# A change to a kernel

A Trainium2 kernel in Tile for eight cores. Each change is traced through the code before it is run; then its result is given, and at the end why.

## The inputs

From the reference program:

~~~python
D_MODEL = 1024
BATCH = 1
SEQ = 256
DEPTH = 2
CHUNK = 64
Q_BLOCK = 128
ROPE_THETA = 500000.0
EPS = 1e-6
A_HEADS = 4
A_HEAD_DIM = 128
A_ROT = A_HEAD_DIM // 4
IDX_HEADS = 8
IDX_DIM = 64
IDX_ROT = IDX_DIM // 4
TOPK_MAX = 256
B_HEADS = 4
B_NOPE = 128
B_ROPE = 64
B_V = 128
B_Q_RANK = 256
B_KV_RANK = 128
C_HEADS = 4
C_HEAD_DIM = 128
C_LEFT_CHUNKS = 8
C_BAND = (C_LEFT_CHUNKS + 1) * CHUNK
REL_CLIP = 128
N_BRANCH = 3
A_QW = A_HEADS * A_HEAD_DIM
B_OUT = B_HEADS * B_V
C_W = C_HEADS * C_HEAD_DIM
IN_SIZES = (A_QW, A_HEAD_DIM, A_HEAD_DIM, IDX_HEADS * IDX_DIM, IDX_DIM, IDX_HEADS,
            B_Q_RANK, B_KV_RANK, B_ROPE, C_W, C_W, C_W, N_BRANCH * D_MODEL)
N_IN = (A_QW + 2 * A_HEAD_DIM + IDX_HEADS * IDX_DIM + IDX_DIM + IDX_HEADS
        + B_Q_RANK + B_KV_RANK + B_ROPE + 3 * C_W + N_BRANCH * D_MODEL)
N_GROUPS = 4
EXPERTS_PER_GROUP = 8
N_EXPERTS = N_GROUPS * EXPERTS_PER_GROUP
TOP_K_EXPERT = 2
D_EXPERT = 256
_drawn_inputs = setup_float32
def setup_float32(seed: int = 0) -> dict:
    key = jax.random.key(0)
    ks = jax.random.split(key, 24)
    L = DEPTH
    f32 = jnp.float32
    def nrm(k, shape, fan):
        return jax.random.normal(k, shape, f32) * (fan ** -0.5)
    def gain(k, shape):
        return 1.0 + 0.05 * jax.random.normal(k, shape, f32)
    return {
        "x": jax.random.normal(ks[0], (BATCH, SEQ, D_MODEL), f32),
        "attn_norm_g": gain(ks[1], (L, D_MODEL)),
        "w_in": nrm(ks[2], (L, D_MODEL, N_IN), D_MODEL),
        "b_q_norm_g": gain(ks[3], (L, B_Q_RANK)),
        "b_w_uq": nrm(ks[4], (L, B_Q_RANK, B_HEADS * (B_NOPE + B_ROPE)), B_Q_RANK),
        "b_kv_norm_g": gain(ks[5], (L, B_KV_RANK)),
        "b_w_ukv": nrm(ks[6], (L, B_KV_RANK, B_HEADS * (B_NOPE + B_V)), B_KV_RANK),
        "c_rel_bias": 0.2 * jax.random.normal(ks[7], (L, C_HEADS, 2 * REL_CLIP + 1), f32),
        "w_proj_a": nrm(ks[8], (L, A_QW, D_MODEL), A_QW),
        "w_proj_b": nrm(ks[9], (L, B_OUT, D_MODEL), B_OUT),
        "w_proj_c": nrm(ks[10], (L, C_W, D_MODEL), C_W),
        "w_out": nrm(ks[11], (L, D_MODEL, D_MODEL), D_MODEL),
        "ffn_norm_g": gain(ks[12], (L, D_MODEL)),
        "w_group": nrm(ks[13], (L, D_MODEL, N_GROUPS), D_MODEL),
        "b_group": 0.01 * jax.random.normal(ks[14], (L, N_GROUPS), f32),
        "w_router": nrm(ks[15], (L, D_MODEL, N_EXPERTS), D_MODEL),
        "b_router": 0.01 * jax.random.normal(ks[16], (L, N_EXPERTS), f32),
        "w_gate": nrm(ks[17], (L, N_EXPERTS, D_MODEL, D_EXPERT), D_MODEL),
        "w_up": nrm(ks[18], (L, N_EXPERTS, D_MODEL, D_EXPERT), D_MODEL),
        "w_down": nrm(ks[19], (L, N_EXPERTS, D_EXPERT, D_MODEL), D_EXPERT),
        "final_norm_g": gain(ks[20], (D_MODEL,)),
    }
def setup_float32(seed=0):
    import zlib
    import numpy as np
    out = dict(_drawn_inputs(seed))
    spreads = {}
    factors = {'b_q_norm_g': 4.706, 'b_group': 2.835}
    for name, (base, spread) in spreads.items():
        noise = np.random.default_rng([zlib.crc32(name.encode()), seed]).standard_normal(out[name].shape)
        drawn = base * np.exp(spread * noise) if base else spread * noise
        out[name] = __import__('jax').numpy.asarray(drawn.astype(out[name].dtype))
    for name, factor in factors.items():
        out[name] = (out[name] * factor).astype(out[name].dtype)
    return out
def setup_inputs():
    return {k: jnp.asarray(v).astype(jnp.bfloat16) for k, v in setup_float32(0).items()}
~~~

## The kernel

This version passes the check below. Parts that the changes do not touch are left out, as marked.

~~~python
import numpy as np
import ml_dtypes
import concourse.bass as bass
from concourse import mybir
BF = mybir.dt.bfloat16
F32 = mybir.dt.float32
AF = mybir.ActivationFunctionType
OP = mybir.AluOpType
AX = mybir.AxisListType
RG = [list(range(8))]
NEG = -1e30
REPL = -3e38
# ... lines 13 to 34 left out
def _tables(period, rot):
# ... lines 36 to 38 left out
    S = np.zeros((128, 256), np.float32)
    R = np.zeros((128, 128), np.float32)
    for b in range(0, 128, period):
        for d in range(rot):
            C[b + d] = c[:, d % h]
            S[b + d] = s[:, d % h]
            if d < h:
                R[b + d + h, b + d] = -1.0
            else:
                R[b + d - h, b + d] = 1.0
    return C, S, R
def _const_tables():
    CA, SA, RA = _tables(128, 32)
    CI, SI, RI = _tables(64, 16)
    CB, SB, RB = _tables(64, 64)
# ... lines 54 to 67 left out
    for c in range(8):
# ... lines 69 to 72 left out
        o = slice(32 * c, 32 * c + 32)
        hs = slice(128 * hf, 128 * hf + 128)
# ... lines 75 to 78 left out
def kernel(tc, ins, outs):
# ... lines 80 to 87 left out
    PE, V, S, G, SY = nc.tensor, nc.vector, nc.scalar, nc.gpsimd, nc.sync
    from contextlib import ExitStack
    with ExitStack() as es:
        cp = es.enter_context(tc.sbuf_pool(name="consts", bufs=1))
        wp = es.enter_context(tc.sbuf_pool(name="weights", bufs=1))
        ap = es.enter_context(tc.sbuf_pool(name="acts", bufs=1))
        sp = es.enter_context(tc.sbuf_pool(name="small", bufs=2))
        pp = es.enter_context(tc.psum_pool(name="ps", bufs=8))
        def ps(dt=F32, n=512):
            return pp.tile([128, n], dt, name="ps", tag="ps")
        pid_s = SY.partition_id()
        pid_t = PE.partition_id()
        half_t = pid_t % 2
        pid_v = V.partition_id()
        mhalf = cp.tile([128, 2], F32, name="mhalf")
        G.memset(mhalf[:], -0.5)
# ... lines 104 to 122 left out
        def gain_tile(src, nm):
            g = cp.tile([128, 256], BF, name=nm)
            v = src.rearrange("(q f) -> q f", q=4)
            dma(out=g[:], in_=v.unsqueeze(0).broadcast_to([32, 4, 256]) if hasattr(v, "broadcast_to") else v)
            return g
        perf = cp.tile([128, 448], F32, name="perf")
        dma(out=perf[:], in_=perf_d[bass.ds(pid_s, 1)].rearrange("o p c -> (o p) c"))
# ... lines 130 to 137 left out
        W = [dict(), dict()]
        def load_attn_a(l):
# ... lines 140 to 144 left out
            wb = wp.tile([128, 8, 448], BF, name="wb", tag="wb")
            for a in (0, 4):
                dma(out=wb[:, a : a + 4, :], in_=src[:, a : a + 4, 1352:1800])
# ... lines 148 to 150 left out
            w.update(wa=wa, wb=wb, gqk=gqk)
        def load_attn_b(l):
            w = W[l]
            src = ins["w_in"][l].rearrange("(k p) c -> p k c", p=128)
            uq = wp.tile([128, 2, 192], BF, name="uq", tag="uq")
            dma(out=uq[:], in_=ins["b_w_uq"][l].rearrange("(k p) c -> p k c", p=128))
            ukv = wp.tile([128, 256], BF, name="ukv", tag="ukv")
            dma(out=ukv[:], in_=ins["b_w_ukv"][l])
            wc = wp.tile([128, 8, 3, 128], BF, name="wc", tag="wc")
            for j in range(3):
                dma(out=wc[:, :, j, :], in_=src[:, :, bass.ds(head_s * 128 + (1800 + 512 * j), 128)])
            wgl = wp.tile([128, 8, 3, 128], BF, name="wgl", tag="wgl")
            for j in range(3):
                dma(out=wgl[:, :, j, :], in_=src[:, :, bass.ds(pid_s * 128 + (3336 + 1024 * j), 128)])
            wpr = wp.tile([128, 3, 4, 128], BF, name="wpr", tag="wpr")
            for j, n in enumerate(("w_proj_a", "w_proj_b", "w_proj_c")):
                dma(out=wpr[:, j], in_=ins[n][l].rearrange("(h p) c -> p h c", p=128))
            wo = wp.tile([128, 1024], BF, name="wo", tag="wo")
            dma(out=wo[:], in_=ins["w_out"][l])
            w.update(uq=uq, ukv=ukv, wc=wc, wgl=wgl, wpr=wpr, wo=wo)
        def load_router(l):
# ... lines 172 to 176 left out
            dma(out=rb[:, 0:4], in_=ins["b_group"][l].unsqueeze(0).broadcast_to([32, 4]))
            dma(out=rb[:, 4:36], in_=ins["b_router"][l].unsqueeze(0).broadcast_to([32, 32]))
# ... lines 179 to 181 left out
        def load_moe(l):
            w = W[l]
            w["wg"], w["wu"], w["wd"] = [], [], []
            for e in range(4):
                g = wp.tile([128, 8, 256], BF, name="wg%d%d" % (l, e))
                dma(out=g[:], in_=ins["w_gate"][l, e].rearrange("(k p) c -> p k c", p=128))
                u = wp.tile([128, 8, 256], BF, name="wu%d%d" % (l, e), tag="wu%d%d" % (l if e < 3 else 0, e))
                dma(out=u[:], in_=ins["w_up"][l, e].rearrange("(k p) c -> p k c", p=128))
                w["wg"].append(g)
                w["wu"].append(u)
            for e in range(4):
                d = wp.tile([128, 2, 1024], BF, name="wd%d%d" % (l, e), tag="wd%d" % e)
                dma(out=d[:], in_=ins["w_down"][l, e].rearrange("(k p) c -> p k c", p=128))
                w["wd"].append(d)
# ... lines 196 to 199 left out
        dma(out=per[:], in_=per_d[bass.ds(pid_s, 1)].rearrange("o p c -> (o p) c"))
# ... lines 201 to 203 left out
        for l in range(2):
# ... lines 205 to 207 left out
            dma(out=ext_d[l, 384:512].unsqueeze(1), in_=rel[:, 256:257].broadcast_to([128, 1]))
# ... lines 209 to 211 left out
        for l in range(2):
            for jt in range(2):
                a = ext_d[l, bass.ds(half_s * 128 + jt * 128, 255)]
                a = bass.AP(a.tensor, a.offset, [[1, 128], [1, 128]])
# ... lines 216 to 224 left out
        ident, RI, RA, sel4, RB = (early[:, 128 * j : 128 * j + 128] for j in range(5))
# ... lines 226 to 230 left out
        cBo, sBo = perf[:, 128:160], perf[:, 160:192]
# ... lines 232 to 235 left out
        V.tensor_copy(identf[:], ident)
# ... lines 237 to 239 left out
        G.tensor_copy(RIf[:], RI)
        RAf = cp.tile([128, 128], F32, name="RAf")
        G.tensor_copy(RAf[:], RA)
        RBf = cp.tile([128, 128], F32, name="RBf")
        G.tensor_copy(RBf[:], RB)
        sel4f = cp.tile([128, 128], F32, name="sel4f")
        G.tensor_copy(sel4f[:], sel4)
        onesf = cp.tile([128, 128], F32, name="onesf")
        G.memset(onesf[:], 1.0)
        ones = cp.tile([128, 128], BF, name="ones")
        G.memset(ones[:], 1.0)
        mean = cp.tile([128, 2], F32, name="mean")
        G.memset(mean[:, 0:1], 1.0 / 256)
        G.memset(mean[:, 1:2], 1.0 / 128)
        eps = cp.tile([128, 1], F32, name="eps")
        G.memset(eps[:], 1e-6)
        def rms_scale(x):
            junk = sp.tile([128, 256], BF, name="junk", tag="junk")
            ss = sp.tile([128, 1], F32, name="ss", tag="ss")
# ... lines 259 to 261 left out
            v = sp.tile([128, 1], F32, name="v", tag="v")
            V.tensor_scalar(v[:], p[:, 0:1], 1.0 / 1024, 1e-6, OP.mult, OP.add)
            r = sp.tile([128, 1], F32, name="r", tag="r")
            G.tensor_tensor(r[:], v[:], mhalf[:, 0:1], OP.pow)
            return r
        def token_rms(pT):
            xsq = ap.tile([128, 256], BF, name="xsq")
            S.activation(xsq[:], pT[:, 0:256], AF.Square)
            p = ps()
            for b in range(2):
                for q in range(4):
                    PE.matmul(p[0:32, 0:1], lhsT=xsq[:, 128 * b + q : 128 * b + 128 : 4], rhs=ones[:, 0:1], start=b + q == 0, stop=b * q == 3)
            v = sp.tile([32, 1], F32, name="v32", tag="v32")
            V.tensor_scalar(v[:], p[0:32, 0:1], 1.0 / 1024, 1e-6, OP.mult, OP.add)
            r = sp.tile([32, 1], F32, name="r32", tag="r32")
            G.tensor_tensor(r[:], v[:], mhalf[0:32, 0:1], OP.pow)
            return r
        def x_transposed(rp):
            pT = ps()
            for b in range(2):
                o = pT[:, 128 * b : 128 * b + 128]
                PE.matmul(o, lhsT=x_own[:, 128 * b : 128 * b + 128], rhs=identf[:], start=True, stop=rp is None)
                if rp is not None:
                    for j in range(8):
                        PE.matmul(o, lhsT=rp[:, j, 128 * b : 128 * b + 128], rhs=ident, start=False, stop=j == 7)
            return pT
        def add_own(rp):
            pa = ps()
            for j in range(8):
# ... lines 291 to 298 stand in the diff
            def send(self, pairs):
                sem = self.cc.sems[self.at]
                self.at += 1
                n = 0
                for o, i, kw in pairs:
                    n += self.cc.remote_dma_broadcast_einops(o, i, remote_sem=sem, **kw)
                return sem, n, [o for o, _, _ in pairs]
            def recv(self, sent_):
                sem, n, bufs = sent_
                self.cc.wait_inc(sem, n, acquire=bufs)
            def close(self):
                self.cm.__exit__(None, None, None)
        def smax(sps, scale):
            m = sp.tile([128, 1], F32, name="m", tag="m")
            V.tensor_reduce(m[:], sps, axis=AX.X, op=OP.max)
            nm = sp.tile([128, 1], F32, name="nm", tag="nm")
            V.tensor_scalar(nm[:], m[:], -scale, None, OP.mult)
            ef = ap.tile([128, 256], F32, name="ef", tag="ef", bufs=2)
            z = sp.tile([128, 1], F32, name="z", tag="z")
            S.activation(ef[:], sps, AF.Exp, bias=nm[:], scale=scale, accum_out=z[:])
            return ef, z
        def snorm(efz, act):
            ef, z = efz
            rz = sp.tile([128, 1], F32, name="rz", tag="rz")
            V.reciprocal(rz[:], z[:])
            e = ap.tile([128, 256], BF, name="e", tag="e", bufs=2)
            if act:
                S.activation(e[:], ef[:], AF.Copy, scale=rz[:])
            else:
                V.tensor_scalar(e[:], ef[:], rz[:], None, OP.mult)
            return e
        def sav(e, v_sb, dst, act):
            pt = ps(BF)
            for j in range(2):
                PE.transpose(pt[:, 128 * j : 128 * j + 128], e[:, 128 * j : 128 * j + 128], ident)
            et = ap.tile([128, 256], BF, name="et", tag="et", bufs=2)
            if act:
                S.activation(et[:], pt[:, 0:256], AF.Copy)
            else:
                V.tensor_copy(et[:], pt[:, 0:256])
            po = ps()
            for j in range(2):
                PE.matmul(po[:, 0:128], lhsT=v_sb[:, j, :], rhs=et[:, 128 * j : 128 * j + 128], start=j == 0, stop=j == 1)
# ... lines 342 to 350 stand in the diff
            w = W[l]
# ... lines 352 to 361 stand in the diff
                            gaT[l][:].rearrange("p (q b) -> p q b", b=2).unsqueeze(3).broadcast_to([128, 4, 2, 32]), OP.mult)
            hTo = ap.tile([128, 2, 8, 32], BF, name="hTo")
            S.activation(hTo[:, 0], xg[:], AF.Copy)
            V.tensor_tensor(hTo[:, 1], xg[:], hTo[:, 0], OP.subtract)
            r32 = token_rms(pT)
            def own(p, j, src, c, rows=slice(0, 128)):
                for k in range(8):
                    PE.matmul(p[rows, 64 * j : 64 * j + 64], lhsT=src[:, k, c : c + rows.stop - rows.start], rhs=hTo[:, :, k, :], start=k == 0, stop=k == 7)
            def fold(x, p, n, parts=128):
                V.tensor_reduce(x, p[:parts, 0 : 64 * n].rearrange("p (j e t) -> p j t e", j=n, e=2), axis=AX.X, op=OP.add)
            pm = ps()
            own(pm, 0, wa, 1280, slice(0, 64))
            own(pm, 0, wa, 1280, slice(64, 128))
            own(pm, 1, wa, 512)
            rd0 = sp.tile([32, 32], F32, name="rd0", tag="rd0")
            V.tensor_scalar(rd0[:], identf[0:32, 0:32], r32[:], None, OP.mult)
            prb = ps()
            PE.matmul(prb[:, 0:32], lhsT=onesf[0:32, :], rhs=rd0[:], start=True, stop=True)
            rbs = ap.tile([128, 32], F32, name="rbs")
            S.activation(rbs[:], prb[:, 0:32], AF.Copy)
            own(pm, 2, wa, 640)
            tabs = ap.tile([128, 4, 32], F32, name="tabs")
            V.tensor_tensor(tabs[:], perf[:, 0:128].rearrange("p (j t) -> p j t", j=4), rbs[:].unsqueeze(1).broadcast_to([128, 4, 32]), OP.mult)
# ... lines 385 to 387 left out
            for i_, rot in enumerate((RIf, RAf)):
                PE.matmul(pr[:, 32 * i_ : 32 * i_ + 32], lhsT=rot[:], rhs=xk[:, i_, :], start=True, stop=True)
            msa = ap.tile([128, 3, 32], F32, name="msa")
            k1 = ap.tile([128, 2, 32], F32, name="k1")
            V.tensor_tensor(k1[:], xk[:], tabs[:, 0:2], OP.mult)
            xv = ap.tile([128, 1, 32], F32, name="xv")
            V.tensor_reduce(xv[:, 0, :], pm[:, 128:192].rearrange("p (e t) -> p t e", e=2), axis=AX.X, op=OP.add)
            k2 = ap.tile([128, 2, 32], F32, name="k2")
            V.tensor_tensor(k2[:], pr[:, 0:64].rearrange("p (j t) -> p j t", j=2), tabs[:, 2:4], OP.mult)
            V.tensor_tensor(msa[:, 2, :], xv[:, 0, :], rbs[:], OP.mult)
            V.tensor_tensor(msa[:, 0:2, :], k1[:], k2[:], OP.add)
            e_a = X.send([(mra[:], msa[:], dict(repeat="R p j t -> S p j (R t)"))])
            hb = ap.tile([128, 8, 32], BF, name="hb")
            G.tensor_tensor(hb[:], xg[:], rbs[:].unsqueeze(1).broadcast_to([128, 8, 32]), OP.mult)
            e_h = X.send([(hT[:], hb[:], dict(repeat="R p k t -> S p k (R t)"))])
            X.recv(e_a)
            X.recv(e_h)
            pq = ps()
            for j in range(4):
                own(pq, j, wa, 768 + 128 * j)
            for j in range(4):
                own(pq, 4 + j, wa, 128 * j)
            xq = ap.tile([128, 2, 4, 32], F32, name="xq")
            fold(xq[:].rearrange("p g j t -> p (g j) t"), pq, 8)
# ... lines 412 to 417 stand in the diff
            for i_, rot in enumerate((RIf, RAf)):
                PE.matmul(pr[:, 128 * i_ : 128 * i_ + 128], lhsT=rot[:], rhs=cl(xq[:, i_]), start=True, stop=True)
            pw2 = ps()
            PE.matmul(pw2[:, 0:8], lhsT=sel4f[0:32, :], rhs=iwo[:], start=True, stop=True)
            q1 = ap.tile([128, 2, 4, 32], F32, name="q1", tag="q1w")
            bt = lambda t: t.unsqueeze(2).broadcast_to([128, 2, 4, 32])
            V.tensor_tensor(q1[:], xq[:], bt(tabs[:, 0:2]), OP.mult)
            q2 = ap.tile([128, 2, 4, 32], F32, name="q2")
            V.tensor_tensor(q2[:], pr[:, 0:256].rearrange("p (g j t) -> p g j t", g=2, j=4), bt(tabs[:, 2:4]), OP.mult)
            qT = ap.tile([128, 2, 4, 32], F32, name="qT")
            V.tensor_tensor(qT[:], q1[:], q2[:], OP.add)
            iqT = qT[:, 0]
            aqT = cl(qT[:, 1])
            iw8 = sp.tile([128, 2, 4], F32, name="iw8", tag="iw8")
# ... lines 432 to 443 stand in the diff
            S.activation(xr0[:], pc[0:64, 96:128], AF.Copy)
            xc = ap.tile([128, 3, 32], F32, name="xc")
            G.tensor_tensor(xc[:], xc0[:], rbs[:].unsqueeze(1).broadcast_to([128, 3, 32]), OP.mult)
            xr = ap.tile([64, 32], F32, name="xr")
            G.tensor_tensor(xr[:], xr0[:], rbs[0:64], OP.mult)
            sqc = ap.tile([128, 3, 32], F32, name="sqc")
            S.activation(sqc[:], xc[:], AF.Square)
            rel = ap.tile([128, 2, 256], F32, name="relw", tag="relwy")
            for s in range(2):
                pi = ps()
                for h4 in range(4):
                    hh = 4 * s + h4
                    b0 = 64 * (hh % 2)
                    PE.matmul(pi[32 * h4 : 32 * h4 + 32, 0:256], lhsT=iqT[b0 : b0 + 64, hh // 2, :],
                              rhs=mra[b0 : b0 + 64, 0, :], start=True, stop=True)
                V.tensor_scalar(rel[:, s, :], pi[:, 0:256], 0.0, iw2[:, s : s + 1], OP.max, OP.mult)
            pl = ps()
            PE.matmul(pl[:, 0:256], lhsT=aqT, rhs=mra[:, 1, :], start=True, stop=False)
            psc = ps()
            PE.matmul(psc[:, 0:256], lhsT=sel4f[:], rhs=rel[:, 0, :], start=True, stop=False)
            PE.matmul(psc[:, 0:256], lhsT=ident, rhs=maskA, start=False, stop=False)
            PE.matmul(psc[:, 0:256], lhsT=sel4f[:], rhs=rel[:, 1, :], start=False, stop=True)
            work = ap.tile([128, 256], F32, name="work", tag="q1w")
            cur = [psc[:, 0:256]]
            def rounds(n):
                for it in range(n):
                    m8 = sp.tile([128, 8], F32, name="m8", tag="m8")
# ... lines 471 to 476 left out
            PE.matmul(pss[0:32, 0:1], lhsT=sqc[:, 1, :], rhs=mean[:, 0:1], start=False, stop=True)
            PE.matmul(pss[0:32, 1:2], lhsT=sqc[:, 2, :], rhs=mean[:, 1:2], start=True, stop=True)
            prk = ps()
            PE.matmul(prk[0:64, 0:32], lhsT=RBf[0:64, 0:64], rhs=xr[:], start=True, stop=True)
            vq = sp.tile([32, 2], F32, name="vq", tag="vq")
            S.activation(vq[:], pss[0:32, 0:2], AF.Identity, bias=eps[0:32, :])
            rq = sp.tile([32, 2], F32, name="rq", tag="rq")
            G.tensor_tensor(rq[:], vq[:], mhalf[0:32, :], OP.pow)
            rd = ap.tile([32, 2, 32], F32, name="rd")
            for j in range(2):
                G.tensor_scalar(rd[:, j, :], identf[0:32, 0:32], rq[:, j : j + 1], None, OP.mult)
            xrp = ap.tile([64, 32], F32, name="xrp")
            S.activation(xrp[:], prk[0:64, 0:32], AF.Copy)
            hTh = hT[:, :, bass.ds(half_t * 128, 128)]
            wc = w["wc"]
            pcq = ps()
            for k in range(8):
                PE.matmul(pcq[:, 0:128], lhsT=wc[:, k, 0, :], rhs=hTh[:, k, :], start=k == 0, stop=k == 7)
            cq = ap.tile([128, 128], F32, name="cq")
            S.activation(cq[:], pcq[:, 0:128], AF.Copy, scale=128.0 ** -0.5)
            prd = ps()
            PE.matmul(prd[:, 0:64], lhsT=onesf[0:32, :], rhs=cl(rd[:]), start=True, stop=True)
            rbc = ap.tile([128, 2, 32], F32, name="rbc")
# ... lines 500 to 513 stand in the diff
            ck = ap.tile([128, 256], F32, name="ck")
            S.activation(ck[:], pk[:, 0:256], AF.Copy)
            pv = ps()
            for tt in range(2):
                for k in range(8):
                    PE.matmul(pv[:, 128 * tt : 128 * tt + 128], lhsT=hT[:, k, 128 * tt : 128 * tt + 128], rhs=wc[:, k, 2, :], start=k == 0, stop=k == 7)
            cv = ap.tile([128, 2, 128], BF, name="cv")
            S.activation(cv[:].rearrange("p a b -> p (a b)"), pv[:, 0:256], AF.Copy)
            plc = ps()
            PE.matmul(plc[:, 0:256], lhsT=cq[:], rhs=ck[:], start=True, stop=False)
            PE.matmul(plc[:, 0:256], lhsT=ident, rhs=maskB, start=False, stop=False)
            PE.matmul(plc[:, 128:256], lhsT=rel_t[l][:, 0, :], rhs=anti, start=False, stop=False)
            PE.matmul(plc[:, 0:128], lhsT=rel_t[l][:, 1, :], rhs=anti, start=False, stop=True)
            rounds(1)
# ... lines 528 to 537 stand in the diff
            av = ap.tile([128, 2, 128], BF, name="av")
            S.activation(av[:].rearrange("p a b -> p (a b)"), pvt[:, 0:256], AF.Copy)
            gt = ap.tile([128, 3, 256], F32, name="gt")
            def gate(j):
                pg = ps()
# ... lines 543 to 561 stand in the diff
            PE.matmul(pqr[0:64, 0:128], lhsT=RBf[0:64, 0:64], rhs=xqr[:], start=True, stop=True)
            r1 = ap.tile([64, 128], F32, name="r1")
            G.tensor_tensor(r1[:], xqr[:], cBh[0:64], OP.mult)
            xqs = ap.tile([64, 128], F32, name="xqs")
            S.activation(xqs[:], pqr[0:64, 0:128], AF.Copy)
            G.tensor_tensor(xqs[:], xqs[:], sBh[0:64], OP.mult)
            qr = ap.tile([64, 128], F32, name="qr")
            G.tensor_tensor(qr[:], r1[:], xqs[:], OP.add)
            rounds(1)
            ec = snorm(efc, True)
            rounds(1)
            oall = ap.tile([128, 3, 128], BF, name="oall")
# ... lines 574 to 599 stand in the diff
            if l == 0:
                G.tensor_copy(blk4f[:], blk4)
                G.tensor_copy(exp4f[:], exp4[0:32, :])
# ... lines 603 to 614 stand in the diff
                        rhs = oTa[:, :, 32 * h : 32 * h + 32]
                    else:
# ... lines 617 to 630 stand in the diff
            r32 = token_rms(pT)
            add_own(rp1)
            prt = ps()
            PE.matmul(prt[:, 0:1], lhsT=exp4f[:], rhs=r32[:], start=True, stop=True)
            rtq = sp.tile([128, 1], F32, name="rtq", tag="rtq")
            V.tensor_copy(rtq[:], prt[:, 0:1])
            plg = ps()
            for k in range(8):
# ... lines 639 to 645 stand in the diff
            V.tensor_reduce(gm[:], lg[:, 0:4], axis=AX.X, op=OP.max)
            ngm = sp.tile([32, 1], F32, name="ngm", tag="ngm")
            V.tensor_scalar(ngm[:], gm[:], -1.0, None, OP.mult)
            eg = sp.tile([32, 4], F32, name="eg", tag="eg")
            zg = sp.tile([32, 1], F32, name="zg", tag="zg")
            S.activation(eg[:], lg[:, 0:4], AF.Exp, bias=ngm[:], accum_out=zg[:])
            ohm = sp.tile([32, 4], F32, name="ohm", tag="ohm")
            V.tensor_scalar(ohm[:], lg[:, 0:4], gm[:], NEG, OP.is_lt, OP.mult)
            lem = sp.tile([32, 32], F32, name="lem", tag="lem")
            V.tensor_tensor(lem[:].rearrange("p (g e) -> p g e", g=4), lg[:, 4:36].rearrange("p (g e) -> p g e", g=4),
                            ohm[:].unsqueeze(2).broadcast_to([32, 4, 8]), OP.add)
            m8 = sp.tile([32, 8], F32, name="m8r", tag="m8r")
            V.max(m8[:], lem[:])
            nm1 = sp.tile([32, 1], F32, name="nm1", tag="nm1")
            V.tensor_scalar(nm1[:], m8[:, 0:1], -1.0, None, OP.mult)
            e2 = sp.tile([32, 1], F32, name="e2", tag="e2")
            S.activation(e2[:], m8[:, 1:2], AF.Exp, bias=nm1[:])
            ee = sp.tile([32, 32], F32, name="ee", tag="ee")
            S.activation(ee[:], lem[:], AF.Exp, bias=nm1[:])
            den = sp.tile([32, 1], F32, name="den", tag="den")
            V.scalar_tensor_tensor(den[:], e2[:], 1.0, zg[:], OP.add, OP.mult)
            rden = sp.tile([32, 1], F32, name="rden", tag="rden")
            V.reciprocal(rden[:], den[:])
            cmb = sp.tile([32, 32], F32, name="cmb", tag="cmb")
# ... lines 670 to 690 stand in the diff
            V.tensor_tensor(gm_[:], pos[:].unsqueeze(2).broadcast_to([128, 8, CAP]), iota.unsqueeze(1).broadcast_to([128, 8, CAP]), OP.is_equal)
            gw = ap.tile([128, 8, CAP], BF, name="gw")
            G.tensor_tensor(gw[:], gm_[:], c4[:].rearrange("p u e -> p (u e)").unsqueeze(2).broadcast_to([128, 8, CAP]), OP.mult)
# ... lines 694 to 738 stand in the diff
                    po = ps()
                    PE.matmul(po[:], lhsT=gwT[:, u, :], rhs=y[:, 512 * n : 512 * n + 512], start=True, stop=True)
                    if n == 0:
# ... lines 742 to 752 stand in the diff
        V.scalar_tensor_tensor(fo[:], x_own[:], r[:], g_fin[:], OP.mult, OP.mult)
        F.recv(F.send([(fa[:], fo[:], dict(repeat="R p f -> S p R f"))]))
        F.close()
        SY.dma_start(out=out[0].rearrange("(r t) (q f) -> (t q) r f", r=8, q=4), in_=fa[:])
~~~

## The check

Each version is built for the chip and then run in the instruction-level simulator with its race detector on. The run must end, and the outputs must be finite and agree with the reference within bounds. A version can fail by a data race, a semaphore race, a deadlock, NaN or inf, wrong values, a read of memory that it has not written, or a refusal by the build. The simulator fills memory that was never written with NaN and refuses most reads of bytes that still belong to an earlier tile. Tile gives a tile its slot at its first write; tiles of one tag take their slots in the order in which the code first writes them, while other ready work may be reordered; a deadlock over slots is found when the kernel is built. The race detector takes semaphore waits and drains, with what follows from them, as order. Queue order serves between TensorE's matmuls and transposes, except in the row-tile case below; on another engine it does not order a compute instruction's write after an earlier compute instruction's read, whatever the distance. It also counts as data races, when nothing orders them, two engines on one PSUM bank and 32-partition quadrant, reads included; two matmuls from different row tiles of one tiling mode into one bank and quadrant; and two Pool instructions in which different Q7 cores both read or both write the same 16 partitions, the cores being counted from each operand's start partition. A wait on an engine's compute instruction covers its earlier compute instructions. Most reads of SBUF or PSUM bytes last written under another tensor's name are refused, padding included.

## Change 1, to the kernel above

~~~diff
--- before.py
+++ after.py
@@ -291,8 +291,8 @@
                 PE.matmul(pa[:, 0:256], lhsT=ident, rhs=rp[:, j, :], start=j == 0, stop=j == 7)
             V.tensor_tensor(x_own[:], pa[:, 0:256], x_own[:], OP.add)
         class Phase:
-            def __init__(self, stream, bufs):
-                self.cm = tc.collective(replica_groups=RG, shared_outs=bufs, sems=len(bufs), stream=stream)
+            def __init__(self, stream, bufs, sems):
+                self.cm = tc.collective(replica_groups=RG, shared_outs=bufs, sems=sems, stream=stream)
                 self.cc = self.cm.__enter__()
                 self.inc = {}
                 self.at = 0
@@ -342,9 +342,7 @@
             S.activation(dst, po[:, 0:128], AF.Copy)
         ET = mybir.EngineType
         es.enter_context(tc.manual_schedule(engines={ET.PE, ET.DVE, ET.Activation, ET.SP, ET.Pool}))
-        ET = mybir.EngineType
-        es.enter_context(tc.manual_schedule(engines={ET.PE, ET.DVE, ET.Activation, ET.SP, ET.Pool}))
-        A2A = dict(rearrange="R (S j) (u f) -> S (j u) R f", sizes={"u": 8, "f": 256})
+        A2A = dict(rearrange="R (S j) (u f) -> S (j u) R f", sizes={"u": 4, "f": 256})
         cl = lambda t: t.rearrange("p j t -> p (j t)")
         rp_prev = None
         for l in range(2):
@@ -352,10 +350,11 @@
             wa, wb = w["wa"], w["wb"]
             hT = ap.tile([128, 8, 256], BF, name="hT", tag="fa")
             mra = ap.tile([128, 3, 256], F32, name="mra")
-            mrb = ap.tile([128, 4, 256], F32, name="mrb")
+            mrb = ap.tile([128, 6, 256], BF, name="mrb")
+            mrk = ap.tile([64, 256], F32, name="mrk")
             oTc = ap.tile([128, 8, 256], BF, name="oTc", tag="oTpart")
             oTa = ap.tile([128, 8, 128], BF, name="oTa")
-            X = Phase("x", [hT[:], mra[:], mrb[:], oTc[:], oTa[:]])
+            X = Phase("x", [hT[:], mra[:], mrb[:], mrk[:], oTc[:], oTa[:]], 5)
             pT = x_transposed(rp_prev)
             xg = ap.tile([128, 8, 32], F32, name="xg", tag="xgh")
             V.tensor_tensor(xg[:].rearrange("p (q b) t -> p q b t", b=2), pT[:, 0:256].rearrange("p (b t q) -> p q b t", b=2, q=4),
@@ -412,6 +411,14 @@
             pw = ps()
             for k in range(16):
                 PE.matmul(pw[0:32, 0:8], lhsT=hTo[:, k // 8, k % 8, :], rhs=wa[:, k % 8, 1344:1352], start=k == 0, stop=k == 15)
+            pc = ps()
+            def latent(j):
+                rows = slice(0, 128 if j < 3 else 64)
+                for e in range(2):
+                    for k in range(8):
+                        PE.matmul(pc[rows, 32 * j : 32 * j + 32], lhsT=wb[:, k, 128 * j : 128 * j + rows.stop], rhs=hTo[:, e, k, :], start=k + e == 0, stop=k * e == 7)
+            latent(0)
+            latent(1)
             iwo = sp.tile([32, 8], F32, name="iwo", tag="iwo")
             S.activation(iwo[:], pw[0:32, 0:8], AF.Copy)
             pr = ps()
@@ -432,12 +439,8 @@
             V.tensor_tensor(iw8[:], pw2[:, 0:8].rearrange("p (s h) -> p s h", s=2), hsel.unsqueeze(1).broadcast_to([128, 2, 4]), OP.mult)
             iw2 = sp.tile([128, 2], F32, name="iw2", tag="iw2")
             V.tensor_reduce(iw2[:], iw8[:], axis=AX.X, op=OP.add)
-            pc = ps()
-            for j in range(4):
-                rows = slice(0, 128 if j < 3 else 64)
-                for e in range(2):
-                    for k in range(8):
-                        PE.matmul(pc[rows, 32 * j : 32 * j + 32], lhsT=wb[:, k, 128 * j : 128 * j + rows.stop], rhs=hTo[:, e, k, :], start=k + e == 0, stop=k * e == 7)
+            latent(2)
+            latent(3)
             xc0 = ap.tile([128, 3, 32], F32, name="xc0")
             S.activation(cl(xc0[:]), pc[:, 0:96], AF.Copy)
             xr0 = ap.tile([64, 32], F32, name="xr0")
@@ -500,14 +503,16 @@
             S.activation(cl(rbc[:]), prd[:, 0:64], AF.Copy)
             xcg = ap.tile([128, 3, 32], F32, name="xcg")
             G.tensor_tensor(xcg[:], xc[:], w["gqk"][:].unsqueeze(2).broadcast_to([128, 3, 32]), OP.mult)
-            msb = ap.tile([128, 4, 32], F32, name="msb")
-            G.memset(msb[64:128, 3, :], 0.0)
-            G.tensor_tensor(msb[0:64, 3, :], xr[:], cBo[0:64], OP.mult)
+            msb = ap.tile([128, 6, 32], BF, name="msb")
+            msk = ap.tile([64, 32], F32, name="msk")
+            G.tensor_tensor(msk[:], xr[:], cBo[0:64], OP.mult)
             G.tensor_tensor(xrp[:], xrp[:], sBo[0:64], OP.mult)
-            G.tensor_tensor(msb[0:64, 3, :], msb[0:64, 3, :], xrp[:], OP.add)
-            G.tensor_tensor(msb[:, 0:2, :], xcg[:, 0:2, :], rbc[:, 0:1, :].broadcast_to([128, 2, 32]), OP.mult)
-            G.tensor_tensor(msb[:, 2, :], xcg[:, 2, :], rbc[:, 1, :], OP.mult)
-            X.recv(X.send([(mrb[:], msb[:], dict(repeat="R p j t -> S p j (R t)"))]))
+            G.tensor_tensor(msk[:], msk[:], xrp[:], OP.add)
+            G.tensor_tensor(xcg[:, 0:2, :], xcg[:, 0:2, :], rbc[:, 0:1, :].broadcast_to([128, 2, 32]), OP.mult)
+            G.tensor_tensor(xcg[:, 2, :], xcg[:, 2, :], rbc[:, 1, :], OP.mult)
+            G.tensor_copy(msb[:, 0:3, :], xcg[:])
+            G.tensor_tensor(msb[:, 3:6, :], xcg[:], msb[:, 0:3, :], OP.subtract)
+            X.recv(X.send([(mrb[:], msb[:], dict(repeat="R p j t -> S p j (R t)")), (mrk[:], msk[:], dict(repeat="R p t -> S p (R t)"))]))
             pk = ps()
             for k in range(8):
                 PE.matmul(pk[:, 0:256], lhsT=wc[:, k, 1, :], rhs=hT[:, k, :], start=k == 0, stop=k == 7)
@@ -528,10 +533,7 @@
             efc = smax(plc[:, 0:256], 1.0)
             if rp_prev is not None:
                 add_own(rp_prev)
-            uq = ap.tile([128, 2, 192], F32, name="uqf")
-            S.activation(uq[:], w["uq"][:], AF.Copy)
-            ukv = ap.tile([128, 256], F32, name="ukvf")
-            S.activation(ukv[:], w["ukv"][:], AF.Copy)
+            uq, ukv = w["uq"], w["ukv"]
             pvt = ps()
             for j in range(2):
                 PE.transpose(pvt[:, 128 * j : 128 * j + 128], mra[:, 2, 128 * j : 128 * j + 128], identf[:])
@@ -543,19 +545,19 @@
                 for k in range(8):
                     PE.matmul(pg[:, 0:256], lhsT=w["wgl"][:, k, j, :], rhs=hT[:, k, :], start=k == 0, stop=k == 7)
                 S.activation(gt[:, j, :], pg[:, 0:256], AF.Tanh, scale=0.5)
-            gate(2)
-            cqh = mrb[:, 0:2, bass.ds(half_t * 128, 128)]
+            cqh = mrb[:, :, bass.ds(half_t * 128, 128)]
             pn = ps()
-            for j in range(2):
-                PE.matmul(pn[0:64, 128:256], lhsT=uq[:, j, 128:192], rhs=cqh[:, j, :], start=j == 0, stop=j == 1)
-            for j in range(2):
-                PE.matmul(pn[:, 0:128], lhsT=uq[:, j, 0:128], rhs=cqh[:, j, :], start=j == 0, stop=j == 1)
+            for i_, (j, z) in enumerate(((0, 0), (1, 1), (0, 3), (1, 4))):
+                PE.matmul(pn[0:64, 128:256], lhsT=uq[:, j, 128:192], rhs=cqh[:, z, :], start=i_ == 0, stop=i_ == 3)
+            for i_, (j, z) in enumerate(((0, 0), (1, 1), (0, 3), (1, 4))):
+                PE.matmul(pn[:, 0:128], lhsT=uq[:, j, 0:128], rhs=cqh[:, z, :], start=i_ == 0, stop=i_ == 3)
             xqr = ap.tile([64, 128], F32, name="xqr")
             S.activation(xqr[:], pn[0:64, 128:256], AF.Copy)
             qn = ap.tile([128, 128], F32, name="qn")
             S.activation(qn[:], pn[:, 0:128], AF.Copy)
             pkn = ps()
-            PE.matmul(pkn[:, 0:256], lhsT=ukv[:, 0:128], rhs=mrb[:, 2, :], start=True, stop=True)
+            for z in (2, 5):
+                PE.matmul(pkn[:, 0:256], lhsT=ukv[:, 0:128], rhs=mrb[:, z, :], start=z == 2, stop=z == 5)
             kn = ap.tile([128, 256], F32, name="kn")
             S.activation(kn[:], pkn[:, 0:256], AF.Copy)
             pqr = ps()
@@ -574,26 +576,29 @@
             sav(ec, cv, oall[:, 1, :], True)
             pbv = ps()
             for tt in range(2):
-                PE.matmul(pbv[:, 128 * tt : 128 * tt + 128], lhsT=mrb[:, 2, 128 * tt : 128 * tt + 128], rhs=ukv[:, 128:256], start=True, stop=True)
+                for z in (2, 5):
+                    PE.matmul(pbv[:, 128 * tt : 128 * tt + 128], lhsT=mrb[:, z, 128 * tt : 128 * tt + 128], rhs=ukv[:, 128:256], start=z == 2, stop=z == 5)
             bv = ap.tile([128, 2, 128], BF, name="bv")
             S.activation(bv[:].rearrange("p a b -> p (a b)"), pbv[:, 0:256], AF.Copy)
             plb = ps()
             PE.matmul(plb[:, 0:256], lhsT=qn[:], rhs=kn[:], start=True, stop=False)
             PE.matmul(plb[:, 0:256], lhsT=ident, rhs=maskB, start=False, stop=False)
-            PE.matmul(plb[:, 0:256], lhsT=qr[:], rhs=mrb[0:64, 3, :], start=False, stop=True)
+            PE.matmul(plb[:, 0:256], lhsT=qr[:], rhs=mrk[:], start=False, stop=True)
             rounds(2)
             selb = ap.tile([128, 256], BF, name="selb")
             V.tensor_scalar(selb[:], work[:], -2e38, NEG, OP.is_gt, OP.mult)
             PE.matmul(pl[:, 0:256], lhsT=ident, rhs=selb[:], start=False, stop=True)
+            efa = smax(pl[:, 0:256], 128.0 ** -0.5)
             efb = smax(plb[:, 0:256], 192.0 ** -0.5)
-            efa = smax(pl[:, 0:256], 128.0 ** -0.5)
-            eb = snorm(efb, False)
             ea = snorm(efa, False)
+            eb = snorm(efb, True)
+            sav(ea, av, oall[:, 2, :], False)
+            e_o = X.send([(oTa[:], oall[:, 2, :], dict(repeat="R p f -> S p R f"))])
             sav(eb, bv, oall[:, 0, :], True)
             e_c = X.send([(oTc[:], oall[:, 0:2, :].rearrange("p a b -> p (a b)"), dict(repeat="R p f -> S p R f"))])
-            sav(ea, av, oall[:, 2, :], False)
+            X.recv(e_o)
             X.recv(e_c)
-            X.recv(X.send([(oTa[:], oall[:, 2, :], dict(repeat="R p f -> S p R f"))]))
+            X.recv(e_c)
             X.close()
             wr = ap.tile([128, 8, 36], F32, name="wr")
             G.tensor_tensor(wr[:], w["wrb"][:], gfT[l][:].unsqueeze(2).broadcast_to([128, 8, 36]), OP.mult)
@@ -603,12 +608,13 @@
             rp1 = ap.tile([128, 8, 256], BF, name="rp1", tag="rp")
             h2 = ap.tile([128, 2, 1024], BF, name="h2")
             ca = ap.tile([128, 2, 32], F32, name="ca")
-            Y = Phase("y", [rp1[:], h2[:], ca[:]])
+            Y = Phase("y", [rp1[:], h2[:], ca[:]], 4)
+            gate(0)
+            gate(2)
             gate(1)
-            gate(0)
             part = ap.tile([128, 2, 1024], BF, name="part", tag="oTpart")
             po = [ps() for _ in range(4)]
-            for n_, j in enumerate((2, 1, 0)):
+            for n_, j in enumerate((0, 2, 1)):
                 pmx = ps()
                 for h in range(4):
                     if j == 0:
@@ -617,14 +623,17 @@
                         rhs = oTc[:, 2 * h : 2 * h + 2, 128 * (j - 1) : 128 * j]
                     PE.matmul(pmx[:, 0:256], lhsT=w["wpr"][:, j, h, :], rhs=rhs, start=h == 0, stop=h == 3)
                 mx = ap.tile([128, 256], BF, name="mx%d" % j)
-                V.scalar_tensor_tensor(mx[:], gt[:, j, :], 1.0, pmx[:, 0:256], OP.add, OP.mult)
+                half = lambda t, h: t.rearrange("p (s h j) -> p h s j", s=8, h=2)[:, h]
+                for h in range(2):
+                    V.scalar_tensor_tensor(mx[:, 128 * h : 128 * h + 128].rearrange("p (s j) -> p s j", s=8), half(gt[:, j, :], h), 1.0, half(pmx[:, 0:256], h), OP.add, OP.mult)
                 for u in range(2):
                     for n in range(2):
-                        PE.matmul(po[2 * u + n][:], lhsT=mx[:, u::2], rhs=w["wo"][:, 512 * n : 512 * n + 512], start=n_ == 0, stop=n_ == 2)
+                        PE.matmul(po[2 * u + n][:], lhsT=mx[:, 128 * u : 128 * u + 128], rhs=w["wo"][:, 512 * n : 512 * n + 512], start=n_ == 0, stop=n_ == 2)
             for u in range(2):
                 S.activation(part[:, u, 0:512], po[2 * u][:], AF.Copy, scale=0.5)
                 V.tensor_scalar(part[:, u, 512:1024], po[2 * u + 1][:], 0.5, None, OP.mult)
-            Y.recv(Y.send([(rp1[:], part[:].rearrange("p u f -> p (u f)"), A2A)]))
+                e_ = Y.send([(rp1[64 * u : 64 * u + 64], part[:, u, :], A2A)])
+                Y.recv(e_)
             pT = x_transposed(rp1)
             h2T = ap.tile([128, 8, 32], F32, name="h2T", tag="xgh")
             V.tensor_copy(h2T[:].rearrange("p (q b) t -> p q b t", b=2), pT[:, 0:256].rearrange("p (b t q) -> p q b t", b=2, q=4))
@@ -639,7 +648,7 @@
                 PE.matmul(plg[0:32, 0:36], lhsT=h2T[:, k, :], rhs=wr[:, k, :], start=k == 0, stop=k == 7)
             h2b = ap.tile([128, 256], BF, name="h2b")
             V.scalar_tensor_tensor(h2b[:], x_own[:], rtq[:], g_ffn[l][:], OP.mult, OP.mult)
-            e_h2 = Y.send([(h2[:].rearrange("p u f -> p (u f)"), h2b[:], dict(repeat="R (t u) f -> S (R t) (u f)", sizes={"u": 8}))])
+            e_h2 = Y.send([(h2[:, h, :], h2b[64 * h : 64 * h + 64, :], dict(repeat="R (t u) f -> S (R t) (u f)", sizes={"u": 4})) for h in range(2)])
             lg = sp.tile([32, 36], F32, name="lg", tag="lg")
             V.scalar_tensor_tensor(lg[:], plg[0:32, 0:36], r32[:], w["rb"][:], OP.mult, OP.add)
             gm = sp.tile([32, 1], F32, name="gm", tag="gm")
@@ -670,21 +679,22 @@
             V.scalar_tensor_tensor(cmb[:], lem[:], m8[:, 1:2], ee[:], OP.is_ge, OP.mult)
             comb = ap.tile([32, 32], F32, name="comb")
             V.tensor_scalar(comb[:], cmb[:], rden[:], 0.5, OP.mult, OP.mult)
-            e_c = Y.send([(ca[:].rearrange("p u e -> p (u e)"), comb[:], dict(repeat="R (t u) e -> S (R t) (u e)", sizes={"u": 2}))])
+            e_c = Y.send([(ca[:].rearrange("p u e -> p (u e)"), comb[:], dict(repeat="R (h t) e -> S (R t) (h e)", sizes={"h": 2}))])
             Y.recv(e_h2)
             Y.recv(e_c)
             Y.close()
             rp2 = ap.tile([128, 8, 256], BF, name="rp2", tag="rp")
-            Z = Phase("z", [rp2[:]])
-            c4 = sp.tile([128, 2, 4], F32, name="c4", tag="c4")
-            V.tensor_copy(c4[:], ca[:, :, bass.ds(pid_v * 4, 4)])
+            Z = Phase("z", [rp2[:]], 2)
+            own4 = ca[:, :, bass.ds(pid_v * 4, 4)]
             sl = sp.tile([128, 2, 4], BF, name="sl", tag="sl")
-            V.tensor_scalar(sl[:], c4[:], 0.0, None, OP.is_gt)
+            V.tensor_scalar(sl[:], own4, 0.0, None, OP.is_gt)
             ppos = ps()
             PE.matmul(ppos[:, 0:8], lhsT=upper, rhs=sl[:].rearrange("p u e -> p (u e)"), start=True, stop=False)
             PE.matmul(ppos[:, 4:8], lhsT=ones[:], rhs=sl[:, 0, :], start=False, stop=True)
             off = sp.tile([128, 8], F32, name="off", tag="off")
             V.tensor_scalar(off[:], sl[:].rearrange("p u e -> p (u e)"), -10000.0, 10000.0, OP.mult, OP.add)
+            c4 = sp.tile([128, 2, 4], F32, name="c4", tag="c4")
+            V.tensor_copy(c4[:], own4)
             pos = sp.tile([128, 8], F32, name="pos", tag="pos")
             V.tensor_tensor(pos[:], ppos[:, 0:8], off[:], OP.add)
             gm_ = ap.tile([128, 8, CAP], BF, name="gsel")
@@ -694,45 +704,46 @@
             gmf = gm_[:].rearrange("p (u e) s -> p u (e s)", u=2)
             gwf = gw[:].rearrange("p (u e) s -> p u (e s)", u=2)
             hg = ap.tile([128, 8, 128], BF, name="hg")
-            for b in range(2):
+            for b in range(4):
                 ph = ps()
-                for kk in range(4):
-                    k = 4 * b + kk
+                for kk in range(2):
+                    k = 2 * b + kk
                     for u in range(2):
                         PE.matmul(ph[:, 128 * kk : 128 * kk + 128], lhsT=h2[:, u, 128 * k : 128 * k + 128], rhs=gmf[:, u, :], start=u == 0, stop=u == 1)
-                dst = hg[:, 4 * b : 4 * b + 4, :].rearrange("p k s -> p (k s)")
-                if b == 0:
-                    S.activation(dst, ph[:], AF.Copy)
+                dst = hg[:, 2 * b : 2 * b + 2, :].rearrange("p k s -> p (k s)")
+                if b % 2 == 0:
+                    S.activation(dst, ph[:, 0:256], AF.Copy)
                 else:
-                    V.tensor_copy(dst, ph[:])
-            hh = ap.tile([128, 4, 2, 32], BF, name="hh")
-            for e2_ in range(2):
-                pa, pu = ps(), ps()
-                for ei in range(2):
-                    e = 2 * e2_ + ei
-                    for (pdst, ww) in ((pa, w["wg"][e]), (pu, w["wu"][e])):
-                        for j in range(2):
-                            c0 = 64 * ei + 32 * j
-                            for k in range(8):
-                                PE.matmul(pdst[:, c0 : c0 + 32], lhsT=ww[:, k, 128 * j : 128 * j + 128], rhs=hg[:, k, 32 * e : 32 * e + 32], start=k == 0, stop=k == 7)
-                th = ap.tile([128, 128], F32, name="th", bufs=2)
-                S.activation(th[:], pa[:, 0:128], AF.Tanh, scale=0.5)
-                tt_ = ap.tile([128, 128], F32, name="tt_", bufs=2)
-                V.scalar_tensor_tensor(tt_[:], th[:], 1.0, pa[:, 0:128], OP.add, OP.mult)
-                V.tensor_tensor(hh[:, 2 * e2_ : 2 * e2_ + 2].rearrange("p e j s -> p (e j s)"), tt_[:], pu[:, 0:128], OP.mult)
+                    V.tensor_copy(dst, ph[:, 0:256])
+            pgu = ps()
+            for i_, ww in enumerate((w["wg"], w["wu"])):
+                for k in range(8):
+                    for e in range(4):
+                        PE.matmul(pgu[32 * e : 32 * e + 32, 256 * i_ : 256 * i_ + 256], lhsT=hg[:, k, 32 * e : 32 * e + 32], rhs=ww[e][:, k, :],
+                                  start=k == 0, stop=k == 7, tile_position=(0, 32 * e))
+            th = ap.tile([128, 256], F32, name="th")
+            S.activation(th[:], pgu[:, 0:256], AF.Tanh, scale=0.5)
+            V.scalar_tensor_tensor(th[:], th[:], 1.0, pgu[:, 0:256], OP.add, OP.mult)
+            hh = ap.tile([128, 256], BF, name="hh")
+            V.tensor_tensor(hh[:], th[:], pgu[:, 256:512], OP.mult)
             pst = ps(BF)
             for u in range(2):
                 PE.transpose(pst[:, 128 * u : 128 * u + 128], gwf[:, u, :], ident)
             gwT = ap.tile([128, 2, 128], BF, name="gwT")
             S.activation(gwT[:].rearrange("p u s -> p (u s)"), pst[:, 0:256], AF.Copy)
-            py = [ps(), ps()]
-            for e in range(4):
-                for n in range(2):
-                    for j in range(2):
-                        PE.matmul(py[n][32 * e : 32 * e + 32, :], lhsT=hh[:, e, j, :], rhs=w["wd"][e][:, j, 512 * n : 512 * n + 512], start=j == 0, stop=j == 1, tile_position=(0, 32 * e))
+            pht = ps(BF)
+            for j in range(2):
+                PE.transpose(pht[:, 128 * j : 128 * j + 128], hh[:, 128 * j : 128 * j + 128], ident)
+            hhT = ap.tile([128, 2, 128], BF, name="hhT")
+            V.tensor_copy(hhT[:].rearrange("p j s -> p (j s)"), pht[:, 0:256])
             y = ap.tile([128, 1024], BF, name="y", tag="relwy")
-            S.activation(y[:, 0:512], py[0][:], AF.Copy)
-            V.tensor_copy(y[:, 512:1024], py[1][:])
+            for n in range(2):
+                py = ps()
+                for j in range(2):
+                    for e in range(4):
+                        PE.matmul(py[32 * e : 32 * e + 32, :], lhsT=hhT[:, j, 32 * e : 32 * e + 32], rhs=w["wd"][e][:, j, 512 * n : 512 * n + 512], start=j == 0, stop=j == 1, tile_position=(0, 32 * e))
+                S.activation(y[:, 512 * n : 512 * n + 256], py[:, 0:256], AF.Copy)
+                V.tensor_copy(y[:, 512 * n + 256 : 512 * n + 512], py[:, 256:512])
             part2 = ap.tile([128, 2, 1024], BF, name="part2", tag="oTpart")
             for u in range(2):
                 for n in range(2):
@@ -742,11 +753,12 @@
                         S.activation(part2[:, u, 0:512], po[:], AF.Copy)
                     else:
                         V.tensor_copy(part2[:, u, 512:1024], po[:])
-            Z.recv(Z.send([(rp2[:], part2[:].rearrange("p u f -> p (u f)"), A2A)]))
+                e_ = Z.send([(rp2[64 * u : 64 * u + 64], part2[:, u, :], A2A)])
+                Z.recv(e_)
             Z.close()
             rp_prev = rp2
         fa = ap.tile([128, 8, 256], BF, name="fa", tag="fa")
-        F = Phase("x", [fa[:]])
+        F = Phase("x", [fa[:]], 1)
         add_own(rp_prev)
         r = rms_scale(x_own[:])
         fo = ap.tile([128, 256], BF, name="fo")
~~~

### Trace

1. Hunks in order.
- `Phase` takes a `sems` count instead of `len(bufs)`.
- One duplicate `ET`/`manual_schedule` pair goes; `A2A` gets `u: 4`.
- `mrb` becomes [128,6,256] BF and `mrk` [64,256] F32 is new; X gets 5 semaphores.
- `latent(0)`, `latent(1)` move before `pr`; `latent(2)`, `latent(3)` stay in the old place.
- `msb` becomes [128,6,32] BF (high and low parts) and `msk` [64,32] F32 is new; one send carries both pairs.
- `uq`, `ukv` are used as BF; `pn`, `pkn`, `pbv` sum over high and low parts; `plb` reads `mrk`.
- The softmax order becomes A then B, with sends `e_o`, `e_c` and three receives.
- Y gets 4 semaphores; gates and projections run in order 0, 2, 1; `mx` is stored by halves; the A2A goes in two sends.
- `h2` is sent in two pairs; `ca` gets a new layout; Z gets 2 semaphores; `c4` is copied later.
- The MoE uses `pgu`, `hh`, `hhT`, a per-n `py`, and two sends into `rp2`; F gets 1 semaphore.

2. Are there enough semaphores? `send` takes `self.cc.sems[self.at]` and adds one to `at`. X sends e_a (0), e_h (1), msb+msk (2), e_o (3), e_c (4): five. Y: u=0 (0), u=1 (1), e_h2 (2), e_c (3): four. Z: two. F: one. Every index is in range.

3. Manual schedule. Before the diff the context was entered twice with the same set; now it is entered once. The set is unchanged, so PE, DVE, Activation, SP and Pool keep code order.

4. Token layout of the split exchange. `half` splits 256 tokens as (s h j) with s=8, h=2, j=16, so row 16s+j of half h is token 32s+16h+j. `mx[:, 128 * u : 128 * u + 128]` puts those rows in `part[:, u, :]`. `A2A` sends [128,1024] as (S 16)(4 256) to 64 partitions 4j+q at base 64u. That gives partition 4(16u+j)+q = 4t+q, the order of `x_own`. First row, u=0, j=0: partition 0; middle, u=1, j=0: 64; last, u=1, j=15, q=3: 127. It agrees.

5. Do `h2` and `ca` use one token order? `h2b[64 * h : 64 * h + 64, :]` holds tokens 16h..16h+15, and (t u) with u=4 goes to partition 16R+t, plane h. `ca` uses (h t) -> (R t)(h e), also token 32R+16h+t. `part2[:, u]` comes from `gwT[:, u, :]` in that order and returns through the same A2A. Consistent, and all of `rp1`/`rp2` is filled by two sends of 64 partitions each, both received before `x_transposed(rp1)`.

6. High and low parts. Pool scales `xcg` in place, copies it to `msb[:, 0:3, :]`, then writes the difference to `msb[:, 3:6, :]`. All 6 planes are written, so the dropped `memset` is not missed: `msk` has 64 rows only and `mrk` is read whole as [64,256]. All these operands start at partition 0, so each Q7 core keeps its own partitions. In `pn` the pairs (0,0),(1,1),(0,3),(1,4) match query planes; `pkn` and `pbv` use (2,5). Matmul operands are BF with BF, and `qr` with `mrk` F32 with F32. The start of the second `pn` group clears the bits of a finished group only, since data stays.

7. `latent` split. `pc` is written as columns 0:32, 32:64, then later 64:96 and 96:128 on rows 0:64. Each j group is closed before the next starts. PE order holds between the parts, and `pr`, `pw2` use other slots. From the first `pT` of a layer the printed allocations up to `pc` are about eight and earlier ones are released by already issued reads, so no held-slot cycle is visible.

8. MoE matmuls. For k=0, `pgu[32e:32e+32, 0:256]` gets start in quadrant e only; e=0..3 sit in different quadrants, so interleaving is safe. The Trainium skill's PSUM page states that groups in different quadrants of one bank are independent. All use row tile 0, so no row-tile conflict. For i_=1, k=0 the bits of the bank are cleared after group 0 ended. Last trip: i_=1, k=7, e=3, columns 256:512, exactly one 2 KiB bank. `hh` [128 slots, 256] transposes into `hhT[:, j, 32e..]`, which is ff by slot; `wd[e][:, j, ...]` is ff by model. Shapes fit.

9. Two engines on one bank: `S.activation(y..., py[:, 0:256])` and `V.tensor_copy(..., py[:, 256:512])` read one tile. Bank-level dependencies serialise two engines within one tensor. The same applies to `pgu`, read by Activation then DVE. One PSUM input per DVE instruction is kept: `tensor_tensor(hh, th, pgu)` has `th` in SBUF.

10. Softmax reorder. `ef`, `e`, `et` have two slots: `efc` is consumed by `snorm(efc, True)` and `ec` by `sav(ec, ...)` before the second new tile is needed. Order of first writes is efa, efb, then ea, eb, matching the readers.

11. Space: `uqf` 1536 B and `ukvf` 1024 B go; `mrb` 4096 to 3072 B, `mrk` adds 1024 B, `hhT` adds 512 B, `th`/`tt_` shrink from 2048 to 1024 B. The sum falls.

12. The receives at the end of X:
`X.recv(e_o)`, `X.recv(e_c)`, `X.recv(e_c)`.
The old third receive was for the `oTa` send; now `e_o` covers it, yet one extra stands there. `recv` runs `self.cc.wait_inc(sem, n, acquire=bufs)`, here twice on sems[4] with the same n. Is sems[4] raised twice? `e_c` is sent once per phase, so each core's semaphore gets n. No other send takes index 4, and `self.inc` is not consulted. If `wait_inc` means a further rise by n, as its name and relative argument say, the first is met at n and the second asks for 2n, which no sender supplies. All eight cores run this code, so all would stop there before `X.close()`.

13. Could the second wait be harmless? Only if `wait_inc` compares with an absolute n. Its implementation is not printed, and the Trainium skill does not say. Elsewhere each send is received once, so no passing line shows a repeated wait being accepted.

14. Forecast: layout, PSUM groups, slots and semaphore counts close. The remaining fault is the doubled `X.recv(e_c)`, met in layer 0 on every schedule if the wait is relative. A hang is the likely result; a pass is possible if a repeated wait is satisfied at once.

Verdict before the run: it deadlocks (chance of passing: 24 in 100).

### Result

The version deadlocked.

~~~text
concourse.bass_interp.DeadlockException: Deadlock detected!
 Core 7 deadlocked waiting for Sem119 (Activation_88), sem=32 is_ge 33 in instruction I-3649
 Core 7 deadlocked waiting for Sem105 (collective_4_88), sem=16 is_ge 32 in instruction I-3644
~~~

## Trying a fix

Step 12 found it. On `collective_4_88`, Core 7 holds sem=16 and waits for 32: `e_c`, slot 4, is sent once and announced by two `X.recv(e_c)` lines. The repair must announce it once; `e_o` keeps its own receive.

~~~diff
--- before.py
+++ after.py
@@ -599,5 +599,4 @@
             X.recv(e_o)
             X.recv(e_c)
-            X.recv(e_c)
             X.close()
             wr = ap.tile([128, 8, 36], F32, name="wr")
~~~

With one announcement, slot 4 is awaited at the 16 that its single send supplies, and slot 3 covers `oTa`. The printed sends and receives in X, Y, Z and F then pair one to one. The patch adds no tile and no semaphore. What remains is a fault that the early stop hid, in the split exchange, the MoE matmuls or the order of the gates; the recount shows none, so a pass is likely. Chance of passing: 88 in 100.

The patched version passed the check.

The pass confirms that one announcement for `e_c` lets the run end with agreeing outputs; the patched version was not run on a chip. The patch cures the fault and gives up no part of the change and no overlap: `e_o` keeps its own receive, and later uses of `oTc` still wait for the send. The printed code shows no other doubled receive. No run tested the split exchange or the MoE rewrite alone.

## Why change 1 failed

The rule is that `wait_inc` by default executes nothing: each call declares a further count, and this core's later accesses to the acquired buffers wait for the total. The end of the kernel waits for every declared count too. Here a `repeat=` push supplies 2 from each of eight cores. Before the change, `X.recv(e_c)` stood once and the `oTa` send had its own receive. A chip would hang as well (not run): the sends never supply the second count.

The trace in hindsight. The forecast of a deadlock was right. Step 12 decided it: sems[4] is raised once and declared twice.

False in step 12: "all would stop there before `X.close()`". `wait_inc` holds no engine; later accesses to `oTc`, and the end of the kernel, wait. Also false: "The old third receive was for the `oTa` send". The old end had two receives, and that was the second.

Step 13 left open whether the wait is absolute; the message shows that counts add up. Step 7's "about eight" rested partly on left-out lines: seven allocations are printed (`pT`, `p`, `pm`, `prb`, `pq`, `pw`, `pc`). Step 8's "columns 256:512, exactly one 2 KiB bank" is false as written: those 256 F32 columns are 1 KiB, the upper half, and the whole 512 columns of `pgu` fill the bank.

The patched version, with all else unchanged, passed in the simulator. That agrees with what steps 2 to 11 concluded for the version as a whole, but tests none of those points alone.

To carry over. When sends and receives of a collective are reordered, pair each receive with one send and compare the counts declared on its semaphore with the increments supplied; a leftover receive makes every later access to its buffer wait for ever, and the end of the kernel waits too.
